# A change to a kernel

A Trainium2 kernel in raw Bass. Each change is traced through the code before it is run; then its result is given, and at the end why.

## The inputs

From the reference program:

~~~python
D_MODEL = 1024
BATCH = 1
SEQ = 256
DEPTH = 1
CHUNK = 64
RET_HEADS = 4
RET_DK = 128
RET_DV = 256
RET_QK_WIDTH = RET_HEADS * RET_DK
RET_V_WIDTH = RET_HEADS * RET_DV
LRU_WIDTH = 1024
LRU_BLOCKS = 4
LRU_BLOCK = LRU_WIDTH // LRU_BLOCKS
LRU_CONV = 4
LRU_C = 8.0
LRU_MIN_RAD = 0.9
LRU_MAX_RAD = 0.999
D_FF = 3 * D_MODEL
FFN_CONV = 3
ROPE_BASE = 10000.0
RMS_EPS = 1e-6
GN_EPS = 1e-6
IN_SIZES = (RET_QK_WIDTH, RET_QK_WIDTH, RET_V_WIDTH, RET_V_WIDTH,
            LRU_WIDTH, LRU_WIDTH, D_MODEL, D_MODEL)
D_IN = sum(IN_SIZES)
SPLIT_POINTS = tuple(sum(IN_SIZES[:i + 1]) for i in range(len(IN_SIZES) - 1))
DEPTH_2 = 2
D_MIX = D_MODEL
GLA_HEADS = 4
GLA_DV = 64
GLA_DK = GLA_DV // 2
GLA_GATE_RANK = 16
GLA_TAU = 16.0
GLA_CHUNK = 64
CONV_CH = D_MIX // 4
CONV_WIDTH = 31
SWA_Q_HEADS = 8
SWA_KV_HEADS = 2
SWA_HEAD_DIM = 64
SWA_WINDOW = 128
SWA_BLOCK = 128
D_FF_2 = 2816
LN_EPS = 1e-5
_drawn_inputs = setup_inputs
def setup_inputs(seed=0):
    out = dict(first_inputs(seed))
    for name, value in second_inputs(seed + 1).items():
        if name != "x":
            out[name + "_2"] = value
    return out
def setup_inputs(seed=0):
    import zlib
    import numpy as np
    out = dict(_drawn_inputs(seed))
    spreads = {}
    factors = {'merge_gate_b': 8.0,
     'ret_gn_w': 4.042,
     'lru_b_r': 52.164,
     'lru_b_i': 29.375,
     'ffn_conv_b': 2.881,
     'conv_ln_b_2': 3.617,
     'lru_conv_b': 3.187,
     'norm2_w': 2.786}
    for name, (base, spread) in spreads.items():
        noise = np.random.default_rng([zlib.crc32(name.encode()), seed]).standard_normal(out[name].shape)
        drawn = base * np.exp(spread * noise) if base else spread * noise
        out[name] = __import__('jax').numpy.asarray(drawn.astype(out[name].dtype))
    for name, factor in factors.items():
        out[name] = (out[name] * factor).astype(out[name].dtype)
    return out
~~~

## The kernel

This version passes the check below. Parts that the changes do not touch are left out, as marked.

~~~python
from contextlib import ExitStack
import numpy as np
import concourse.bass as bass
from concourse import mybir
F32 = mybir.dt.float32
F32R = mybir.dt.float32r
I32 = mybir.dt.int32
U8 = mybir.dt.uint8
ACT = mybir.ActivationFunctionType
ALU = mybir.AluOpType
AX = mybir.AxisListType.X
P = 128
T = 256
TT = T // P
D = 1024
KT = D // P
UC = 256
FT = UC // P
NS = 3
# ... lines 20 to 22 left out
LAYERS = 2
SWH, SWD = 8, 64
# ... lines 25 to 27 left out
LEV = 8
# ... lines 29 to 40 left out
U1_END = U1_DOWN + 12
UL_DOWN = NF2
UL_MIX = NF2 + 12
UL_WOUT = UL_MIX + 9
UL_UP_B = UL_WOUT + 4
UL = UL_UP_B + NF2 + 12
# ... lines 47 to 53 left out
G1_END = G1_UP + NF1
GL = 9
NG = NF2 // 2
# ... lines 57 to 63 stand in the diff
WIDE_ORDER = ((0, 0), (1, 0), (0, 1), (1, 1))
# ... lines 65 to 71 stand in the diff
def tail_passes(units):
    both, last = units[:-HELD], units[-HELD:]
    return [(c, t) for c in both for t in range(TT)] + [(c, t) for t in range(TT) for c in last]
# ... lines 75 to 90 left out
DONE, USED = pass_counts()
# ... lines 92 to 102 left out
def tables():
# ... lines 104 to 116 left out
        after = (a[:, None] > mid[None, :]) & (a[:, None] <= a[None, :])
        before = (a[:, None] > a[None, :]) & (a[:, None] <= mid[None, :])
# ... lines 119 to 125 left out
    alibi = np.where((d >= 0) & (d < P), -d, -1e30)
# ... lines 127 to 132 left out
    names, at, parts = {}, 0, []
# ... lines 134 to 138 left out
    return names, np.concatenate(parts, axis=1), near.transpose(1, 0, 2).reshape(P, -1).astype(np.float32)
# ... lines 140 to 142 left out
def after(eng, s, n, e=0):
# ... lines 144 to 147 left out
def build(nc, io, out):
    with ExitStack() as ctx:
        def sb(name, shape, dt=F32, scope=ctx):
            return scope.enter_context(nc.sbuf_tensor(name, shape, dt))
        def sem(name):
            return ctx.enter_context(nc.semaphore(name))
# ... lines 154 to 161 left out
        raw = [sb(f"raw{s}", [P, KT, UC]) for s in range(NS)]
        w_hi = [sb(f"w_hi{s}", [P, KT, UC], F32R) for s in range(NS)]
        w_lo = [sb(f"w_lo{s}", [P, KT, UC], F32R) for s in range(NS)]
        keep = sb("keep", [P, NKEEP])
        def const(name):
            return keep[:, COLS[name][0]:COLS[name][1]]
        ident, means, headsel = const("ident"), const("means"), const("headsel")
# ... lines 169 to 173 left out
        var4, rs4 = sb("var4", [P, 4]), sb("rs4", [P, 4])
        r_sq = sb("r_sq", [P, 2])
        rb = sb("rb", [P, T])
# ... lines 177 to 180 left out
        sink_row = sb("sink_row", [1, LAYERS * 16])
        sinks = sb("sinks", [P, LAYERS, 16])
# ... lines 183 to 205 left out
        th, hb, ab = (sb(n, [P, m, T], scope=ff) for n, m in (("th", NS), ("hb", 4), ("ab", NS)))
        gu = sb("gu", [P, NS, 2, T], scope=ff)
        ff.close()
        m2 = ExitStack()
        ek = sb("ek", [P, 2, TT, LEV, P], scope=m2)
        qg, kg = sb("qg", [P, T], scope=m2), sb("kg", [P, T], scope=m2)
        vg = sb("vg", [P, TT, 256], scope=m2)
        s_gla = sb("s_gla", [P, TT, GH, P], scope=m2)
# ... lines 214 to 233 stand in the diff
        psm = ctx.enter_context(nc.psum_tensor("psm", [P, 4, 512], F32))
        ps7 = ctx.enter_context(nc.psum_tensor("ps7", [P, 512], F32))
        raw_loaded = [sem(f"raw_loaded{s}") for s in range(NS)]
        w_hi_ready, w_split, unit_used = sem("w_hi_ready"), sem("w_split"), sem("unit_used")
        rg_done, group_evac = sem("rg_done"), sem("group_evac")
        psm_full, psm_free, ps7_full, ps7_free, stat_full = (sem(n) for n in (
            "psm_full", "psm_free", "ps7_full", "ps7_free", "stat_full"))
# ... lines 241 to 263 left out
        near_done, og_sq, yc_ready, yc_sq, silu_in, silu_th, glu_th, gr_th = (sem(n) for n in (
            "near_done", "og_sq", "yc_ready", "yc_sq", "silu_in", "silu_th", "glu_th", "gr_th"))
        up_ready, tap_product, dve_tap, ring_sum, ss_ready, ss_exp, p_ready = (sem(n) for n in (
# ... lines 267 to 286 left out
        RING_SUMS = len(RING_TAPS) - 1
        def x_count(i, t, h):
            return 4 * i + 2 * t + h + 1
        def pair2(bank):
            return bank.rearrange("p (a b) -> p a b", a=2)
        block = ctx.enter_context(nc.Block())
        @block.sync
        def _(sp):
            def fill(c, halves):
                s = c % NS
                if c >= NS:
                    sp.wait_ge(w_split, c - NS + 1)
# ... lines 299 to 317 left out
            cols = [at + UC * i for at, m in ((0, 2), (512, 2), (1024, 4), (3072, 4), (4096, 4), (2048, 4))
# ... lines 319 to 357 left out
            for l in range(LAYERS):
# ... lines 359 to 374 left out
                sp.wait_ge(psm_full, PSM_1 + PSM_L * l + PSM_CROSS + 1)
# ... lines 376 to 383 left out
        def _(pool):
# ... lines 385 to 400 left out
            def power_heads(n):
                done["head"] += 1
                pool.wait_ge(var8_ready, done["head"])
# ... lines 404 to 409 left out
            for l in range(LAYERS):
                tile_roots(True, True)
                g_mix = G1_END + GL * l
# ... lines 413 to 425 stand in the diff
                        if k > 1:
# ... lines 427 to 434 stand in the diff
                    nc.gpsimd.tensor_tensor(
# ... lines 436 to 446 stand in the diff
                tile_roots(True, True)
                tile_roots(True, l < LAYERS - 1)
        @block.scalar
        def _(act):
# ... lines 451 to 456 left out
            def link(ins):
                count["chain"] += 1
                ins.then_inc(act_chain, 1)
                act.wait_ge(act_chain, count["chain"])
            def loads(c):
                return 32 * (c // NS + 1 + sum(q <= c and q % NS == c % NS for q in QUERY_UNITS))
            def hi(c):
# ... lines 464 to 467 left out
                if c >= NS:
                    act.wait_ge(unit_used, USED[c - NS])
                n = 16 if c in GATE_UNITS else UC
                nc.scalar.activation(w_hi[s][:, :, 0:n], raw[s][:, :, 0:n], ACT.Copy).then_inc(w_hi_ready, 1)
            def norm_hi():
                for k in range(KT):
                    count["normed"] += 1
                    act.wait_ge(normed, count["normed"])
                    nc.scalar.activation(a_hi[:, k, :], hn[:, k, :], ACT.Copy).then_inc(a_hi_ready, 1)
            def y_square(c, t, n, scale, ready=None):
                act.wait_ge(*(ready or (unit_used, DONE[c, t])))
# ... lines 479 to 494 left out
            def turned_hi(i, t, group, col):
                for h in range(2):
                    act.wait_ge(xt_full, x_count(i, t, h))
                    for k in range(4 * h, 4 * h + 4):
                        at = k % 4 * P
                        ins = nc.scalar.activation(a_hi[:, k, t * P:t * P + P], xt_bank(t, h)[:, at:at + P], ACT.Identity,
                                                   scale=vecs[:, group, col + k:col + k + 1])
                    ins.then_inc(a_hi_ready, 1)
            def operand_hi(dst, src, ready, used=0):
                act.wait_ge(*ready)
                if used:
                    act.wait_ge(unit_used, USED[used - 1])
                nc.scalar.activation(dst, src, ACT.Copy).then_inc(op_hi_ready, 1)
# ... lines 508 to 512 left out
            act.dma_start(sink_row[:, :], io["sink_row"]).then_inc(small_loaded, 16)
# ... lines 514 to 523 left out
            for u in range(4):
                hi(u + 2)
                act.wait_ge(unit_used, USED[u])
                for half in range(2):
                    to, of = 64 * half, 64 * (1 - half)
                    nc.scalar.activation(qk_sw[to:to + 64, 2 * u:2 * u + 2, :], pair2(stream[u % 3][of:of + 64, :]),
                                         ACT.Copy).then_inc(swapped, 1)
# ... lines 531 to 534 left out
            nc.scalar.activation(sin2[:, :], ang[:, 0, :], ACT.Sin, scale=const("sgn")).then_inc(trig_ready, 1)
# ... lines 536 to 544 left out
            for k in range(KT):
                nc.scalar.activation(xc[:, k, :], xl[:, k, 3:3 + T], ACT.Identity,
                                     bias=vecs[:, 0, V1["lconv_b"] + k:V1["lconv_b"] + k + 1],
                                     scale=vecs[:, 0, V1["lconv_w"] + 24 + k:V1["lconv_w"] + 25 + k]).then_inc(lru_conv0, 1)
# ... lines 549 to 553 left out
            for n in range(4):
# ... lines 555 to 557 left out
                nc.scalar.activation(g_ret[:, 2 * n:2 * n + 2, :], pair2(stream[u % 3][:, :]), ACT.Tanh,
                                     scale=0.5).then_inc(act_gate, 1)
# ... lines 560 to 617 left out
            def hidden_hi(j):
                act.wait_ge(group_evac, G1_UP + j + 1)
                nc.scalar.activation(h_hi[:, j, :], hb[:, j % 3, :], ACT.Copy).then_inc(h_hi_ready, 1)
            def gelu_tanh(j):
                act.wait_ge(cube_ready, j + 1)
                nc.scalar.activation(th[:, j % 3, :], cub[:, j % 3, :], ACT.Tanh, scale=SQ2PI * GELU_C).then_inc(th_ready, 1)
            for j in range(NF1):
                act.wait_ge(unit_used, USED[U1_UP + j])
                nc.scalar.activation(cg[:, j % 3, :], stream[(G1_UP + j) % 3][:, 0:T], ACT.Identity,
                                     bias=vecs[:, 1, V1B["fconv_b"] + j:V1B["fconv_b"] + j + 1],
                                     scale=vecs[:, 1, V1B["fconv_w"] + 2 * NF1 + j:V1B["fconv_w"] + 2 * NF1 + j + 1]
# ... lines 629 to 633 left out
                nc.scalar.activation(cub[:, j % 3, :], cg[:, j % 3, :], ACT.Square).then_inc(csq_ready, 1)
# ... lines 635 to 653 left out
            def ffn(c0, f):
                def pair_hi(g):
                    act.wait_ge(ht_full, NG * f + g + 1)
                    nc.scalar.activation(h_hi[:, 2 * g:2 * g + 2, :], pair2(h_bank(g)), ACT.Copy).then_inc(h_hi_ready, 1)
                for j in range(NF2):
                    g = j // 2
                    if j % 2:
                        for t in range(TT):
                            act.wait_ge(unit_used, DONE[c0 + j, t])
                            act.wait_ge(rstd_ready, root_count(norm_of(f), False, t))
                            nc.scalar.activation(th_t[:, 2 * (g % 2) + t, :], up_bank(g, t)[:, 0:UC], ACT.Tanh,
                                                 scale=rs4[:, 2 + t:3 + t]).then_inc(th_ready, 1)
# ... lines 666 to 678 left out
            def between(i, last, scale, group=None, col=None, next_scale=None):
# ... lines 680 to 684 left out
                y_square(last, 1, 1, scale)
                if group is not None:
                    x_square(i, 0, next_scale)
                hi(last + 3)
                if group is not None:
                    turned_hi(i, 1, group, col)
# ... lines 691 to 697 stand in the diff
                made = {"n": 0}
                def products(to):
                    act.wait_ge(up_ready, l + 1)
                    for n in range(made["n"], to):
                        tap, slot = RING_TAPS[n], RING_SLOTS[n]
                        earlier = [q for q in range(n) if RING_SLOTS[q] == slot]
                        if earlier:
                            act.wait_ge(ring_sum, RING_SUMS * l + ring_sum_of(earlier[-1]))
                        for f in range(2):
                            at = VL["conv_w"] + 2 * tap + f
                            ins = nc.scalar.activation(ring[slot][:, f, :], up[:, f, tap:tap + T], ACT.Identity,
                                                       scale=vecs[:, 2 + l, at:at + 1])
                        ins.then_inc(tap_product, 1)
# ... lines 711 to 720 stand in the diff
                    ins.then_inc(ss_exp, 1)
                def turned_probabilities(b, banks):
                    act.wait_ge(pt_full, 2 * l + b + 1)
                    for m, at in enumerate((8 * b, 8 * b + 4, 2 * SWH + 4 * b)):
                        ins = nc.scalar.activation(pt[:, at:at + 4, :], banks[m].rearrange("p (n i) -> p n i", n=4), ACT.Copy)
                    ins.then_inc(pt_free, 1)
                hi(cm + 3)
                act.wait_ge(ps7_full, ps70 + PS7_Z + 1)
                link(nc.scalar.activation(lg[:, 0, :], ps7[:, 0:T], ACT.Abs))
                link(nc.scalar.activation(lg[:, 0, :], lg[:, 0, :], ACT.Exp, scale=-1.0))
                nc.scalar.activation(lg[:, 0, :], lg[:, 0, :], ACT.Ln, bias=one[:, 0:1]).then_inc(ez_ready, 1)
                hi(cm + 4)
                act.wait_ge(lev_ready, l + 1)
                for t in range(TT):
                    for m in range(2):
                        ins = nc.scalar.activation(ek[:, 0, t, 4 * m:4 * m + 4, :],
                                                   psm[:, 2 * t + m, :].rearrange("p (n i) -> p n i", n=4), ACT.Exp)
                    ins.then_inc(e_ready, 1)
                hi(cm + 5)
# ... lines 740 to 768 stand in the diff
                act.wait_ge(silu_in, l + 1)
                nc.scalar.activation(th2[:, :, :], yc[:, :, :], ACT.Tanh).then_inc(silu_th, 1)
                operand_hi(b_hi[:, 2:4, :], hn[:, 2:4, :], op(op0 + 2))
# ... lines 772 to 789 left out
        def _(dve):
# ... lines 791 to 797 left out
            def link(ins):
                after(dve, dve_chain, mark(ins), chain["e"])
            def lo(c):
                if c >= TOTAL_UNITS:
                    return
# ... lines 803 to 810 stand in the diff
                count["op_lo"] += 1
                dve.wait_ge(op_hi_ready, count["op_lo"])
                V.tensor_tensor(dst, src, hi_part.bitcast(F32), ALU.subtract).then_inc(op_split, 1)
            def inv_rms(p7):
                dve.wait_ge(ps7_full, p7 + 1)
                V.tensor_copy(rb[:, :], ps7[:, T:2 * T]).then_inc(ps7_free, 1)
                dve.wait_ge(ps7_free, p7 + 1)
            def normalise(group, col):
                def lo_tile(k):
                    dve.wait_ge(a_hi_ready, k + 1)
                    V.tensor_tensor(a_lo[:, k, :], hn[:, k, :], a_hi[:, k, :].bitcast(F32),
                                    ALU.subtract).then_inc(a_split, 1)
                for k in range(KT):
                    V.scalar_tensor_tensor(out=hn[:, k, :], in0=psm[:, k // 2, k % 2 * T:k % 2 * T + T],
                                           scalar=vecs[:, group, col + k:col + k + 1],
                                           in1=rb[:, :], op0=ALU.mult, op1=ALU.mult).then_inc(normed, 1)
# ... lines 827 to 830 left out
            def turned_lo(i, t, group, col):
                for h in range(2):
                    dve.wait_ge(a_hi_ready, KT + x_count(i, t, h))
                    for k in range(4 * h, 4 * h + 4):
                        at, tok = k % 4 * P, slice(t * P, t * P + P)
                        V.scalar_tensor_tensor(out=a_lo[:, k, tok], in0=xt_bank(t, h)[:, at:at + P],
                                               scalar=vecs[:, group, col + k:col + k + 1],
                                               in1=a_hi[:, k, tok].bitcast(F32), op0=ALU.mult,
                                               op1=ALU.subtract).then_inc(a_split, 1)
# ... lines 840 to 846 left out
            def add_half(c, t, n):
                dve.wait_ge(unit_used, DONE[c, t])
# ... lines 849 to 894 left out
            for u in range(4):
                lo(u + 2)
                dve.wait_ge(swapped, 2 * u + 2)
                V.tensor_copy(qk_raw[:, 2 * u:2 * u + 2, :], pair2(stream[u % 3][:, :])).then_inc(group_evac, 1)
# ... lines 899 to 1094 left out
            for j in range(NF1):
# ... lines 1096 to 1099 left out
                bank, c = stream[(G1_UP + j) % 3], cg[:, j % 3, :]
# ... lines 1101 to 1144 left out
            def ffn(c0, f, i):
# ... lines 1146 to 1152 left out
                def pair_lo(g):
                    dve.wait_ge(h_hi_ready, NF1 + NG * f + g + 1)
                    V.tensor_tensor(h_lo[:, 2 * g:2 * g + 2, :], pair2(h_bank(g)), h_hi[:, 2 * g:2 * g + 2, :].bitcast(F32),
                                    ALU.subtract).then_inc(h_split, 1)
# ... lines 1157 to 1195 left out
            for l in range(LAYERS):
                c0, g0 = U1_END + UL * l, G1_END + GL * l
                psm0, ps70, st0 = PSM_1 + PSM_L * l, PS7_1 + PS7_L * l, ST_1 + ST_L * l
# ... lines 1199 to 1201 left out
                cm, gm = c0 + UL_MIX, g0
                at = ffn(c0, 2 * l, N_L + 3 * l)
                between(N_L + 3 * l, cm - 1, at, group, 16, RMS_EPS)
                def bank(n):
                    return stream[(gm + n) % 3]
                def conv(n, to):
                    dve.wait_ge(up_ready, l + 1)
                    for n in range(n, to):
                        tap = DVE_TAPS[n]
                        if n:
                            dve.wait_ge(dve_tap, len(DVE_TAPS) * l + n)
                        for f in range(2):
                            x, w = up[:, f, tap:tap + T], vec("conv_w", 2 * tap + f)
                            if n == 0:
                                ins = V.tensor_scalar(yc[:, f, :], x, w, vec("conv_b", f), ALU.mult, ALU.add)
                            else:
                                ins = V.scalar_tensor_tensor(out=yc[:, f, :], in0=x, scalar=w, in1=yc[:, f, :],
                                                             op0=ALU.mult, op1=ALU.add)
                        ins.then_inc(dve_tap, 1)
                def gla_scores(t):
                    dve.wait_ge(zeroed, 2 * l + 1)
                    dve.wait_ge(psm_full, psm0 + PSM_GLA + t + 1)
                    V.tensor_copy(s_gla[0:64, t, :, 64:P], psm[0:64, :, 0:64])
                    for level in range(1, LEV):
                        ins = V.copy_predicated(s_gla[:, t, :, 0:64], masks[:, level - 1:level, :].broadcast_to([P, GH, 64]),
                                                psm[:, :, 64 * level:64 * level + 64])
                        if level < LEV - 1:
                            link(ins)
                    ins.then_inc(psm_free, 1)
                def window_scores(b):
# ... lines 1232 to 1239 stand in the diff
                def read_pair(n, dst, scale):
                    dve.wait_ge(unit_used, USED[cm + n])
                    V.scalar_tensor_tensor(out=dst, in0=pair2(bank(n)[:, :]), scalar=scale, in1=over2(rb[:, :]),
# ... lines 1243 to 1257 stand in the diff
                                    mx_half(3, b).rearrange("p (n o) -> p n o", o=1).broadcast_to([P, 8, P]),
                                    ALU.mult).then_inc(p_ready, 1)
                inv_rms(ps70 + PS7_RB)
# ... lines 1261 to 1266 stand in the diff
                dve.wait_ge(unit_used, USED[cm + 1])
# ... lines 1268 to 1273 stand in the diff
                    dve.wait_ge(e_ready, TT * l + t + 1)
                    V.tensor_tensor(qe[:, t, :, :], ek[:, 0, t, :, :],
                                    qg[:, t * P:t * P + P].rearrange("p (o i) -> p o i", o=1).broadcast_to([P, LEV, P]),
                                    ALU.mult).then_inc(qe_ready, 1)
                lo(cm + 5)
                read_pair(3, th2[:, :, :], 1.0)
                dve.wait_ge(zeroed, 2 * l + 2)
                dve.wait_ge(group_evac, gm + 3)
# ... lines 1282 to 1317 stand in the diff
                V.scalar_tensor_tensor(out=gr[:, :, :], in0=th2[:, :, :], scalar=1.0, in1=gr[:, :, :],
                                       op0=ALU.add, op1=ALU.mult).then_inc(gate_ready, 1)
                dve.wait_ge(ps7_full, ps70 + PS7_GBC + 1)
                for f in range(2):
                    ins = V.scalar_tensor_tensor(out=og[:, f, :], in0=og[:, f, :], scalar=vec("gla_g", f),
                                                 in1=ps7[:, f * T:f * T + T], op0=ALU.mult, op1=ALU.mult)
                ins.then_inc(ps7_free, 1)
                dve.wait_ge(ps7_free, ps70 + PS7_GBC + 1)
# ... lines 1326 to 1337 stand in the diff
                dve.wait_ge(ring_sum, RING_SUMS * (l + 1))
                V.tensor_tensor(yc[:, :, :], yc[:, :, :], y_pool, ALU.add).then_inc(yc_ready, 1)
                dve.wait_ge(conv_full, 2 * l + 1)
                dve.wait_ge(yc_ready, l + 1)
                V.tensor_tensor(yc[:, :, :], yc[:, :, :], over2(cbank[:, T:2 * T]), ALU.subtract).then_inc(centred, 1)
                dve.wait_ge(stat_full, st0 + ST_CVAR + 1)
                V.tensor_scalar(var2[:, :], cbank[:, 0:2], LN_EPS, None, ALU.add).then_inc(centred_var, 1)
                lo(cm + 12)
# ... lines 1346 to 1380 left out
        def _(pe):
            passed = {"n": 0}
            def mm(dst, lhs, rhs, start, stop):
                return nc.tensor.matmul(dst, lhs, rhs, start=start, stop=stop, skip_group_check=True)
            def split_unit(c):
                pe.wait_ge(w_split, c + 1)
            def end_pass(ins, c, t=0):
                passed["n"] += 1
                assert DONE[c, t] == passed["n"], (c, t)
                ins.then_inc(unit_used, 1)
# ... lines 1391 to 1404 left out
            def token_major(s, dst, col, width, at, begin, tiles=range(TT)):
                for t in tiles:
                    to = dst[:, at + t * width:at + t * width + width]
                    tok = slice(t * P, t * P + P)
                    for k in range(KT):
                        w = slice(col, col + width)
                        mm(to, a_hi[:, k, tok], w_hi[s][:, k, w], begin and t == 0 and k == 0, False)
                        mm(to, a_lo[:, k, tok], w_hi[s][:, k, w], False, False)
                        ins = mm(to, a_hi[:, k, tok], w_lo[s][:, k, w], False, t == TT - 1 and k == KT - 1)
                return ins
# ... lines 1415 to 1426 left out
            def deep_pass(c, t, hi_t, lo_t, ks, first, last, ready, between):
# ... lines 1428 to 1430 left out
                for n in range(2):
                    cols = slice(512 * n, 512 * n + 512)
# ... lines 1433 to 1564 left out
            def down(c0, nf, split, f, next_turn):
                for c, t in tail_passes(range(c0, c0 + 12)):
# ... lines 1567 to 1570 left out
                    wide_pass(c, t, y_bank(t, n), h_hi, h_lo, range(4 * kg, min(4 * kg + 4, nf)), first, last,
                              lambda k: pe.wait_ge(h_split, split(k)))
# ... lines 1573 to 1597 left out
            for l in range(LAYERS):
                c0, g0 = U1_END + UL * l, G1_END + GL * l
                psm0, ps70 = PSM_1 + PSM_L * l, PS7_1 + PS7_L * l
# ... lines 1601 to 1603 left out
                cm, gm = c0 + UL_MIX, g0
                def bank(n):
                    return stream[(gm + n) % 3]
                def psm_ready(n):
                    pe.wait_ge(psm_free, psm0 + n)
                def cols(tile, n):
                    return tile[:, n * P:n * P + P]
                def head(tile, h):
                    return tile[GDK * h:GDK * h + GDK]
                def gla_scores(t):
# ... lines 1614 to 1627 left out
                    ins.then_inc(psm_full, 1)
                def window_scores(b):
                    psm_ready(PSM_SWA + b)
                    pe.wait_ge(e_ready, TT * (l + 1))
                    pe.wait_ge(group_evac, gm + 6 + b)
                    for n in range(4):
                        half, j = n % 2, 2 * b + n // 2
                        part = slice(SWD * half, SWD * half + SWD)
                        mm(psm[:, n, 0:T], qs[part, j, P:T], ks[part, :], True, False)
                        ins = mm(psm[:, n, T:384], qs[part, j, 0:P], ks[part, 0:P], False, True)
                    ins.then_inc(psm_full, 1)
                def probabilities(b, banks):
# ... lines 1640 to 1646 stand in the diff
                    return slice(GDV * (h % 2), GDV * (h % 2) + GDV), T * (h // 2), slice(GDV * h, GDV * h + GDV)
                def unit(u):
                    split_unit(cm + u)
                    bank_free(gm + u)
                def first_half(u, ready=None):
                    feature_major((cm + u) % NS, bank(u), BOTH[0:1], a_hi, a_lo, True, False, ready=ready)
                def second_half(u):
                    end_pass(feature_major((cm + u) % NS, bank(u), BOTH[1:2], a_hi, a_lo, False, True), cm + u)
# ... lines 1655 to 1661 left out
                pe.wait_ge(group_evac, gm + 1)
                pe.wait_ge(ps7_free, ps70 + PS7_Z)
                for t in range(TT):
                    ins = mm(cols(ps7, t), cols(glr_t[0:17, :], t), w2aug[:, l, :], t == 0, t == 1)
                ins.then_inc(ps7_full, 1)
# ... lines 1667 to 1669 left out
                pe.wait_ge(ps7_free, ps70 + PS7_Z + 1)
# ... lines 1671 to 1673 left out
                for t in range(TT):
                    g_t = cols(lg[:, 1, :], t)
                    mm(psm[:, 2 * t, :], g_t, lev[:, 0:4 * P], True, True)
                    mm(psm[:, 2 * t + 1, 0:3 * P], g_t, lev[:, 4 * P:7 * P], True, False)
                    ins = mm(psm[:, 2 * t + 1, 3 * P:4 * P], g_t, cols(lev, 7 + t), False, True)
                ins.then_inc(lev_ready, 1)
                second_half(2)
                unit(3)
                first_half(3)
                second_half(3)
# ... lines 1684 to 1694 stand in the diff
                ins.then_inc(psm_full, 1)
                unit(6)
                first_half(6)
                window_scores(0)
                second_half(6)
                unit(7)
                token_major((cm + 7) % NS, bank(7), 0, 256, 0, True, (0,))
# ... lines 1702 to 1705 left out
                pe.wait_ge(group_evac, gm + 8)
                pe.wait_ge(ps7_free, ps70 + PS7_PV)
# ... lines 1708 to 1720 left out
                ins.then_inc(ps7_full, 1)
                psm_ready(PSM_L)
                probabilities(0, [psm[:, m, :] for m in range(3)])
                def window_out():
                    for h in range(SWH):
                        f, part = h // 2, slice(SWD * (h % 2), SWD * (h % 2) + SWD)
                        half, j = h // 4, h % 4
                        slot = 4 * (j // 2) + 2 * (j % 2) + half
# ... lines 1729 to 1737 left out
                pe.wait_ge(og_sq, l + 1)
                pe.wait_ge(ps7_free, ps70 + PS7_GBC)
# ... lines 1740 to 1752 left out
                ins.then_inc(ps7_full, 1)
                pe.wait_ge(group_evac, gm + 9)
# ... lines 1755 to 1782 left out
def kernel(**inputs):
# ... lines 1784 to 1801 left out
    gate2 = np.concatenate([np.asarray(inputs["gla_w_gate2_2"]), np.asarray(inputs["gla_b_gate_2"])[:, None]], axis=1)
    sink = np.asarray(inputs["swa_sinks_2"]).reshape(LAYERS, 2, 2, 2).transpose(0, 2, 3, 1).reshape(LAYERS, 1, 8)
# ... lines 1804 to 1810 stand in the diff
        sent[name] = np.ascontiguousarray(inputs[name])
    nc = bacc.Bacc("TRN2", target_bir_lowering=False, num_devices=1)
# ... lines 1813 to 1818 left out
~~~

## The check

Each version is built for the chip and then run in the instruction-level simulator with its race detector on. The run must end, and the outputs must be finite and agree with the reference within bounds. A version can fail by a data race, a semaphore race, a deadlock, NaN or inf, wrong values, a read of memory that it has not written, or a refusal by the build. The simulator fills memory that was never written with NaN and refuses most reads of bytes that still belong to an earlier tile.

## Change 1, to the kernel above

~~~diff
--- before.py
+++ after.py
@@ -57,7 +57,7 @@
 PSM_SC, PSM_O, PSM_MEAN, PSM_VAR, PSM_1 = range(5)
 (PSM_GLA, PSM_CROSS, PSM_SWA, PSM_L) = (0, 2, 3, 5)
 PS7_N0, PS7_SINK, PS7_1 = range(3)
-(PS7_RB, PS7_Z, PS7_PV, PS7_GBC, PS7_L) = range(5)
+(PS7_RB, PS7_Z, PS7_V, PS7_PV, PS7_GBC, PS7_L) = range(6)
 ST_RMEAN, ST_RVAR, ST_1 = range(3)
 (ST_GLA, ST_CVAR, ST_L) = range(3)
 DOWN_KG = ((0, 1, 2, 3, 4, 5), (5, 0, 1, 2, 3, 4))
@@ -65,7 +65,7 @@
 MIX_ROWS = (0, 2, 3, 1)
 HELD = 3
 GATE_UNITS = [U1_END + UL * l + UL_MIX for l in range(LAYERS)]
-DVE_TAPS = (3, 7, 11, 15, 19, 23, 27)
+DVE_TAPS = (2, 5, 8, 11, 14, 17, 20, 23, 26, 29)
 RING_TAPS = tuple(tap for tap in range(TAPS) if tap not in DVE_TAPS)
 RING_SLOTS = tuple(n % 10 if n < 14 else (1, 5, 8, 9)[n % 4] for n in range(len(RING_TAPS)))
 LAST_SHARED = max(n for n, s in enumerate(RING_SLOTS) if s not in (1, 5, 8, 9))
@@ -214,20 +214,22 @@
         s_cross = sb("s_cross", [P, GH, P], scope=m2)
         pt = sb("pt", [P, 24, P], scope=m2)
         vs = sb("vs", [P, TT, P], scope=m2)
-        ss = sb("ss", [P, SWH, 384], scope=m2)
+        ss = sb("ss", [P, SWH, 3 * (P + 1)], scope=m2)
         mx = sb("mx", [P, 4, 16], scope=m2)
         up = sb("up", [P, 2, T + TAPS - 1], scope=m2)
         yc, yc_ring = (sb(n, [P, 2, T], scope=m2) for n in ("yc", "yc_ring"))
         gr, og, th2, sq2 = (sb(n, [P, 2, T], scope=m2) for n in ("gr", "og", "th2", "sq2"))
         m2.close()
         cg, cub = gu[:, :, 0, :], gu[:, :, 1, :]
+        def keys(slot, n):
+            return ss[:, slot, n * (P + 1):n * (P + 1) + P]
         def mx_half(row, b):
             return mx[:, row, 8 * b:8 * b + 8]
         th_t = gu[:, :, :, :].rearrange("p s a n -> p (s a) n")
         qe = sq[:, :, :].rearrange("p (t a) (b i) -> p t (a b) i", t=TT, b=2)
-        lg, qs, ca, ks = (pt[:, a:a + 2 * n, :].rearrange("p (n b) i -> p n (b i)", b=2)
-                          for a, n in ((0, 5), (10, 4), (18, 2), (22, 1)))
-        ks = ks[:, 0, :]
+        lg, qs, ca = (pt[:, a:a + 2 * n, :].rearrange("p (n b) i -> p n (b i)", b=2)
+                      for a, n in ((0, 5), (10, 4), (18, 2)))
+        ks, v_t = sq2[:, 0, :], sq2[:, 1, :]
         y_pool = hn[:, 4:6, :]
         ring = [*(even[:, n] for n in range(RING)), *(odd[:, n] for n in range(RING)), yc_ring[:, :, :], hn[:, 6:8, :]]
         stream = [ctx.enter_context(nc.psum_tensor(f"stream{n}", [P, 512], F32)) for n in range(3)]
@@ -413,13 +415,6 @@
                 pool.wait_ge(group_evac, g_mix + 1)
                 nc.gpsimd.memset(s_gla[:, :, :, 0:64], 0.0).then_inc(zeroed, 1)
                 nc.gpsimd.memset(up[:, :, 0:TAPS - 1], 0.0).then_inc(zeroed, 1)
-                cm = U1_END + UL * l + UL_MIX
-                def split(c):
-                    s = c % NS
-                    pool.wait_ge(w_hi_ready, c + 1)
-                    pool.wait_ge(w_split, c)
-                    nc.gpsimd.tensor_tensor(w_lo[s][:, :, :], raw[s][:, :, :], w_hi[s][:, :, :].bitcast(F32),
-                                            ALU.subtract).then_inc(w_split, 1)
                 def ring_sums(first, to):
                     for k in range(first, to + 1):
                         pool.wait_ge(tap_product, len(RING_TAPS) * l + k + 1)
@@ -427,8 +422,6 @@
                             pool.wait_ge(ring_sum, RING_SUMS * l + k - 1)
                         nc.gpsimd.tensor_tensor(y_pool, ring[RING_SLOTS[0]] if k == 1 else y_pool, ring[RING_SLOTS[k]],
                                                 ALU.add).then_inc(ring_sum, 1)
-                split(cm + 3)
-                split(cm + 4)
                 for t in range(TT):
                     pool.wait_ge(group_evac, g_mix + 2)
                     pool.wait_ge(e_ready, TT * l + t + 1)
@@ -436,11 +429,9 @@
                         ek[:, 1, t], ek[:, 0, t],
                         kg[:, t * P:t * P + P].rearrange("p (o i) -> p o i", o=1).broadcast_to([P, LEV, P]),
                         ALU.mult).then_inc(ke_ready, 1)
-                split(cm + 6)
-                ring_sums(1, 16)
-                split(cm + 9)
+                ring_sums(1, 17)
                 power_heads(8)
-                ring_sums(17, RING_SUMS)
+                ring_sums(18, RING_SUMS)
                 pool.wait_ge(centred_var, l + 1)
                 nc.gpsimd.tensor_tensor(rstd2[:, :], var2[:, :], mhalf[:, 0:1].broadcast_to([P, 2]),
                                         ALU.pow).then_inc(conv_rstd, 1)
@@ -691,7 +682,7 @@
                     x_square(i, 1, next_scale)
             for l in range(LAYERS):
                 c0, g0 = U1_END + UL * l, G1_END + GL * l
-                ps70, op0 = PS7_1 + PS7_L * l, 7 + 2 * l
+                psm0, ps70, op0 = PSM_1 + PSM_L * l, PS7_1 + PS7_L * l, 7 + 2 * l
                 ffn(c0, 2 * l)
                 cm, gm = c0 + UL_MIX, g0
                 between(N_L + 3 * l, cm - 1, 1 / 16, 2 + l, 16, 1 / 32)
@@ -711,10 +702,9 @@
                     made["n"] = to
                 def softmax_rows(b):
                     for n in range(8):
-                        yield 8 * b + n, ss[:, 4 * b + n % 4, 0:T] if n < 4 else ss[:, 4 * b + n % 4, T:384]
+                        yield 8 * b + n, ss[:, 4 * b + n % 4, 0:2 * P + 1] if n < 4 else ss[:, 4 * b + n % 4, 2 * P + 1:3 * P + 2]
                 def exponentials(b):
                     act.wait_ge(ss_ready, 2 * l + b + 1)
-                    nc.scalar.activation(mx_half(2, b), mx_half(2, b), ACT.Exp)
                     for n, scores in softmax_rows(b):
                         ins = nc.scalar.activation(scores, scores, ACT.Exp, bias=mx[:, 3, n:n + 1],
                                                    accum_out=mx[:, 0, n:n + 1])
@@ -740,29 +730,39 @@
                 act.wait_ge(group_evac, gm + 4)
                 nc.scalar.activation(th2[:, :, :], th2[:, :, :], ACT.Tanh, scale=0.5).then_inc(glu_th, 1)
                 hi(cm + 6)
-                products(4)
+                products(5)
                 hi(cm + 7)
-                products(8)
+                products(9)
+                act.wait_ge(ps7_full, ps70 + PS7_V + 1)
+                nc.scalar.activation(vs[:, :, :], ps7[:, 0:T].rearrange("p (t n) -> p t n", t=TT), ACT.Copy).then_inc(ps7_free, 1)
+                act.wait_ge(psm_full, psm0 + PSM_CROSS + 1)
+                nc.scalar.activation(s_cross[:, :, :], psm[:, :, 0:P], ACT.Copy).then_inc(psm_free, 1)
                 hi(cm + 8)
                 products(17)
                 exponentials(0)
+                act.wait_ge(unit_used, USED[cm + 7])
+                act.wait_ge(group_evac, gm + 7)
+                for t in range(TT):
+                    ins = nc.scalar.activation(vg[:, t, :], stream[(gm + 7) % 3][:, t * T:t * T + T], ACT.Identity,
+                                               scale=rs4[:, 2 + t:3 + t])
+                ins.then_inc(group_evac, 1)
                 hi(cm + 9)
                 products(19)
                 exponentials(1)
-                act.wait_ge(ps7_free, ps70 + PS7_PV + 1)
-                nc.scalar.activation(sq2[:, :, :], og[:, :, :], ACT.Square).then_inc(og_sq, 1)
+                act.wait_ge(ps7_full, ps70 + PS7_PV + 1)
+                nc.scalar.activation(sq2[:, :, :], pair2(ps7[:, :]), ACT.Square).then_inc(og_sq, 1)
+                nc.scalar.activation(og[:, :, :], pair2(ps7[:, :]), ACT.Copy).then_inc(ps7_free, 1)
                 turned_probabilities(0, [psm[:, m, :] for m in range(3)])
                 hi(cm + 10)
                 turned_probabilities(1, [psm[:, 3, :], stream[2][:, :], stream[0][:, :]])
                 act.wait_ge(group_evac, gm + 9)
                 nc.scalar.activation(th2[:, :, :], gr[:, :, :], ACT.Tanh, scale=0.5).then_inc(gr_th, 1)
-                products(20)
+                products(len(RING_TAPS))
                 hi(cm + 11)
                 act.wait_ge(ring_sum, RING_SUMS * l + ring_sum_of(LAST_SHARED))
                 operand_hi(b_hi[:, 0:2, :], hn[:, 0:2, :], op(op0 + 1))
                 for m in range(2):
                     operand_hi(b_hi[:, 4 + 2 * m:6 + 2 * m, :].rearrange("p f n -> p (f n)"), stream[m][:, :], (pv_full, l + 1))
-                products(len(RING_TAPS))
                 act.wait_ge(centred, l + 1)
                 nc.scalar.activation(th2[:, :, :], yc[:, :, :], ACT.Square).then_inc(yc_sq, 1)
                 hi(cm + 12)
@@ -803,8 +803,6 @@
                 s = c % NS
                 dve.wait_ge(w_hi_ready, c + 1)
                 n = 16 if c in GATE_UNITS else UC
-                if any(c - n in GATE_UNITS for n in (5, 7, 10)):
-                    dve.wait_ge(w_split, c)
                 V.tensor_tensor(w_lo[s][:, :, 0:n], raw[s][:, :, 0:n], w_hi[s][:, :, 0:n].bitcast(F32),
                                 ALU.subtract).then_inc(w_split, 1)
             def operand_lo(dst, src, hi_part):
@@ -1232,8 +1230,10 @@
                     dve.wait_ge(psm_full, psm0 + PSM_SWA + b + 1)
                     for n in range(4):
                         head = (n % 2) * 4 + 2 * b + n // 2
-                        ins = V.scalar_tensor_tensor(out=ss[:, 4 * b + n, :], in0=const("alibi"), scalar=2.0 ** -(head + 1),
-                                                     in1=psm[:, n, 0:384], op0=ALU.mult, op1=ALU.add)
+                        ins = V.scalar_tensor_tensor(
+                            out=ss[:, 4 * b + n, :].rearrange("p (n i) -> p n i", n=3)[:, :, 0:P],
+                            in0=const("alibi").rearrange("p (n i) -> p n i", n=3), scalar=2.0 ** -(head + 1),
+                            in1=psm[:, n, 0:384].rearrange("p (n i) -> p n i", n=3), op0=ALU.mult, op1=ALU.add)
                     ins.then_inc(psm_free, 1)
                 def over2(ap):
                     return ap.rearrange("p (o n) -> p o n", o=1).broadcast_to([P, 2, T])
@@ -1243,15 +1243,16 @@
                                            op0=ALU.mult, op1=ALU.mult).then_inc(group_evac, 1)
                 def softmax_shift(b):
                     dve.wait_ge(psm_free, psm0 + PSM_SWA + b + 1)
-                    V.tensor_reduce(mx[:, 0, 8 * b:8 * b + 4], ss[:, 4 * b:4 * b + 4, 0:T], AX, ALU.max)
-                    link(V.tensor_reduce(mx[:, 0, 8 * b + 4:8 * b + 8], ss[:, 4 * b:4 * b + 4, T:384], AX, ALU.max))
-                    sink = sinks[:, l, 8 * b:8 * b + 8]
-                    link(V.tensor_tensor(mx_half(1, b), mx_half(0, b), sink, ALU.max))
-                    V.tensor_tensor(mx_half(2, b), sink, mx_half(1, b), ALU.subtract)
-                    V.tensor_scalar(mx_half(3, b), mx_half(1, b), -1.0, None, ALU.mult).then_inc(ss_ready, 1)
+                    V.tensor_reduce(mx[:, 0, 8 * b:8 * b + 4], ss[:, 4 * b:4 * b + 4, 0:2 * P + 1], AX, ALU.max)
+                    link(V.tensor_reduce(mx[:, 0, 8 * b + 4:8 * b + 8], ss[:, 4 * b:4 * b + 4, 2 * P + 1:3 * P + 2], AX, ALU.max))
+                    V.tensor_scalar(mx_half(3, b), mx_half(0, b), -1.0, None, ALU.mult).then_inc(ss_ready, 1)
+                def sink_columns():
+                    for n in range(2):
+                        ins = V.tensor_copy(ss[:, :, P + n * (P + 1):P + n * (P + 1) + 1],
+                                            sinks[:, l, 0:SWH].rearrange("p (s o) -> p s o", o=1))
+                    link(ins)
                 def softmax_scale(b):
                     dve.wait_ge(ss_exp, 2 * l + b + 1)
-                    link(V.tensor_tensor(mx_half(0, b), mx_half(0, b), mx_half(2, b), ALU.add))
                     link(V.reciprocal(mx_half(3, b), mx_half(0, b)))
                     dve.wait_ge(ke_ready, TT * (l + 1))
                     V.tensor_tensor(ek[:, 0, b, :, :], ident.rearrange("p (o i) -> p o i", o=1).broadcast_to([P, 8, P]),
@@ -1261,6 +1262,7 @@
                 dve.wait_ge(pool_init, 4)
                 dve.wait_ge(unit_used, USED[cm])
                 V.tensor_tensor(glr_t[0:16, :], bank(0)[0:16, 0:T], rb[0:16, :], ALU.mult).then_inc(group_evac, 1)
+                lo(cm + 3)
                 dve.wait_ge(ez_ready, l + 1)
                 V.scalar_tensor_tensor(out=lg[:, 1, :], in0=ps7[:, 0:T], scalar=0.0, in1=lg[:, 0, :],
                                        op0=ALU.min, op1=ALU.subtract).then_inc(ps7_free, 1)
@@ -1268,6 +1270,8 @@
                 V.scalar_tensor_tensor(out=qg[:, :], in0=bank(1)[:, 0:T], scalar=GDK ** -0.5, in1=rb[:, :],
                                        op0=ALU.mult, op1=ALU.mult)
                 V.tensor_tensor(kg[:, :], bank(1)[:, T:2 * T], rb[:, :], ALU.mult).then_inc(group_evac, 1)
+                sink_columns()
+                lo(cm + 4)
                 read_pair(2, ca[:, :, :], 0.5)
                 for t in range(TT):
                     dve.wait_ge(group_evac, gm + 2)
@@ -1282,36 +1286,28 @@
                 dve.wait_ge(glu_th, l + 1)
                 V.scalar_tensor_tensor(out=up[:, :, TAPS - 1:TAPS - 1 + T], in0=th2[:, :, :], scalar=1.0,
                                        in1=ca[:, :, :], op0=ALU.add, op1=ALU.mult).then_inc(up_ready, 1)
+                lo(cm + 6)
                 gla_scores(0)
-                dve.wait_ge(unit_used, USED[cm + 4])
-                V.tensor_tensor(ks[:, :], bank(4)[:, 0:T], rb[:, :], ALU.mult)
-                for t in range(TT):
-                    ins = V.tensor_scalar(vs[:, t, :], bank(4)[:, T + t * P:T + t * P + P], rs4[:, 2 + t:3 + t], None, ALU.mult)
-                ins.then_inc(group_evac, 1)
+                read_pair(4, sq2[:, :, :], 1.0)
                 gla_scores(1)
                 lo(cm + 7)
                 read_pair(5, qs[:, 0:2, :], SWD ** -0.5)
-                dve.wait_ge(psm_full, psm0 + PSM_CROSS + 1)
-                V.tensor_copy(s_cross[:, :, :], psm[:, :, 0:P]).then_inc(psm_free, 1)
                 lo(cm + 8)
                 window_scores(0)
                 softmax_shift(0)
                 read_pair(6, qs[:, 2:4, :], SWD ** -0.5)
+                conv(0, 2)
                 window_scores(1)
                 softmax_shift(1)
-                dve.wait_ge(unit_used, USED[cm + 7])
-                for t in range(TT):
-                    ins = V.tensor_scalar(vg[:, t, :], bank(7)[:, t * T:t * T + T], rs4[:, 2 + t:3 + t], None, ALU.mult)
-                ins.then_inc(group_evac, 1)
                 softmax_scale(0)
-                conv(0, 1)
-                dve.wait_ge(ps7_full, ps70 + PS7_PV + 1)
-                V.tensor_copy(og[:, :, :], pair2(ps7[:, :])).then_inc(ps7_free, 1)
+                lo(cm + 9)
+                conv(2, 4)
+                dve.wait_ge(group_evac, gm + 8)
                 read_pair(8, gr[:, :, :], 1.0)
                 softmax_scale(1)
                 dve.wait_ge(stat_full, st0 + ST_GLA + 1)
                 V.tensor_scalar(var8[:, :], ps7[:, 0:8], RMS_EPS, None, ALU.add).then_inc(var8_ready, 1)
-                conv(1, 4)
+                conv(4, 6)
                 lo(cm + 10)
                 dve.wait_ge(group_evac, gm + 9)
                 dve.wait_ge(gr_th, l + 1)
@@ -1326,12 +1322,12 @@
                 dve.wait_ge(gate_ready, l + 1)
                 V.scalar_tensor_tensor(out=hn[:, 0:2, :], in0=og[:, :, :], scalar=0.5, in1=gr[:, :, :],
                                        op0=ALU.mult, op1=ALU.mult).then_inc(op_ready, 1)
-                conv(4, 6)
+                conv(6, 8)
                 operand_lo(b_lo[:, 0:2, :], hn[:, 0:2, :], b_hi[:, 0:2, :])
                 for m in range(2):
                     operand_lo(b_lo[:, 4 + 2 * m:6 + 2 * m, :].rearrange("p f n -> p (f n)"), stream[m][:, :],
                                b_hi[:, 4 + 2 * m:6 + 2 * m, :].rearrange("p f n -> p (f n)"))
-                conv(6, 7)
+                conv(8, 10)
                 lo(cm + 11)
                 cbank = stream[2]
                 dve.wait_ge(dve_tap, len(DVE_TAPS) * (l + 1))
@@ -1640,7 +1636,7 @@
                     pe.wait_ge(p_ready, 2 * l + b + 1)
                     for n in range(12):
                         slot, key, at = (n // 2, n % 2, n // 2) if n < 8 else (n - 8, 2, n - 4)
-                        ins = mm(cols(banks[n // 4], n % 4), cols(ss[:, 4 * b + slot, :], key), ek[:, 0, b, at, :],
+                        ins = mm(cols(banks[n // 4], n % 4), keys(4 * b + slot, key), ek[:, 0, b, at, :],
                                  n % 4 == 0, n % 4 == 3)
                     ins.then_inc(pt_full, 1)
                 def value(h):
@@ -1684,11 +1680,16 @@
                 unit(4)
                 first_half(4)
                 gla_scores(0)
-                end_pass(token_major((cm + 4) % NS, bank(4), P, P, T, False), cm + 4)
+                second_half(4)
                 unit(5)
                 first_half(5)
                 gla_scores(1)
                 second_half(5)
+                pe.wait_ge(group_evac, gm + 5)
+                pe.wait_ge(ps7_free, ps70 + PS7_V)
+                for t in range(TT):
+                    ins = nc.tensor.transpose(cols(ps7, t), cols(v_t, t), ident)
+                ins.then_inc(ps7_full, 1)
                 psm_ready(PSM_CROSS)
                 for h in range(GH):
                     ins = mm(psm[:, h, 0:P], head(ek[:, 1, 0, LEV - 1, :], h), head(qe[:, 1, LEV - 1, :], h), True, True)
@@ -1804,7 +1805,7 @@
     sent = {
         "table": TABLE, "masks": MASKS, "vec_rows": vec_rows.reshape(P, -1),
         "gate2": np.ascontiguousarray(gate2.transpose(1, 0, 2)).reshape(17, -1),
-        "sink_row": np.ascontiguousarray(np.concatenate([sink[..., :4], sink[..., :4], sink[..., 4:], sink[..., 4:]], axis=-1)).reshape(1, -1),
+        "sink_row": np.ascontiguousarray(np.concatenate([sink, sink], axis=-1)).reshape(1, -1),
     }
     for name in ("x", "positions", "w_in", "w_ret_o", "lru_w_r", "lru_w_i", "w_lru_o", "w_out", "ffn_w_up", "ffn_w_down",
                  "ffn_w_gate_2", "ffn_w_up_2", "ffn_w_down_2", "w_in_2", "w_out_2", "norm_f_w", "norm_g_2"):
~~~

### Trace

1. Hunks in order.
- `PS7_V` is inserted, so `PS7_L` becomes 5.
- `DVE_TAPS` goes from 7 to 10 taps, so `RING_TAPS` is 21 and `RING_SUMS` 20.
- `ss` rows grow from 384 to 387 floats. `keys()` is new, and `ks` moves from `pt` to `sq2[:,0]`, with `v_t` at `sq2[:,1]`.
- Pool loses `split` for cm+3, 4, 6 and 9, and its ring sums now break at 17.
- ACT gains the `vs`, `s_cross`, `vg` and `og` evacuations, a softmax without the separate sink exponential, and new product counts.
- DVE gains `lo(cm+3/4/6/9)` and `sink_columns`, loses the moved evacuations, and has its `conv` respread.
- PE makes unit 4 feature-major, then transposes V through `ps7`.
- The host's sink row changes order.

2. Sink layout. A row of 387 is three groups of 129: key 0 at 0..127, spare 128, key 1 at 129..256, spare 257, key 2 at 258..385, pad 386. `sink_columns` writes 128 and 257. The rows are `0:257` and `257:386`, so each holds exactly one sink. Is the order of sinks the same? Formerly entry 8b+n held `sink[4b+n%4]`. Now slot 4b+n%4 receives `sinks[:, l, slot]` from `[sink, sink]`, the same value. The strided write in `window_scores` takes `[:, :, 0:P]` of each 129 and leaves both spares alone. Column 386 is read by nobody. `keys(slot, 2)` spans 258..385, which is right.

3. Softmax order. `sink_columns` ends with `link(ins)`, so it completes before either `tensor_reduce`. The maximum goes to `mx` row 0, is linked, and is negated into row 3 with `ss_ready`. ACT overwrites row 0 through `accum_out` only after `ss_ready`. The accumulated sum already contains exp(sink−max), so dropping the row 2 addition preserves the denominator. In layer 1 the exponentiated sinks are rewritten. DVE had waited for `ss_exp` and PE reads only `keys`, so no reader of the spares remains.

4. Ring slots. For n = 10..20 the slots are 0,1,2,3,8,9,1,5,8,9,1. The earlier users of n=16, 18, 19 and 20 are 11, 14, 15 and 16. Could `products(21)` wait on a sum behind `power_heads`? Its largest need is sum 16, inside `ring_sums(1,17)`. Sum 17 needs product count 18, supplied by `products(19)`. Sums 18..20 follow `products(21)`. No circle. `LAST_SHARED` is 13, ahead of both. The body of `ring_sum_of` is left out; sum k consumes slot entry k.

5. DVE taps: ranges 0–2, 2–4, 4–6, 6–8 and 8–10 cover ten. The largest slice is 29:285 of 286. Each tap after the first waits for `dve_tap` to reach 10l+n, so the in-place `yc` update is ordered.

6. Weight splits. DVE now runs `lo` for cm+3, 4, 5, 6, 7, 8, 9, 10 in order, so `w_split` has one incrementer here and the removed ordering wait has no job. `w_lo[s]` is free because `hi(c)` waits `USED[c-NS]` before `w_hi_ready`, on which `lo` waits.
Does an early `lo` hang? `lo(cm+3)` needs `hi(cm+3)`, which ACT issues before its Z wait. `lo(cm+4)` needs `hi(cm+4)` after Ln, and DVE has already passed `ez_ready`. `lo(cm+6)` needs the ACT step after `glu_th`, also passed. `lo(cm+8)` needs ACT through V and CROSS; PE reaches those after `read_pair(4)` and `gla_scores(1)`, which DVE has issued. `lo(cm+9)` needs `exponentials(0)` and `vg`; `vg` needs `USED[cm+7]` and evacuation 7, `read_pair(6)`, earlier on DVE. Closed.

7. Unit 4 and V. `second_half(4)` completes the feature-major pair, and `read_pair(4)` scales both halves by `rb` into `sq2`, evacuation 5. PE waits `gm + 5` and `ps7_free` at base+2 (RB and Z freed), then transposes two 128×128 fp32 blocks into `ps7[:,0:256]`. The result is token-major, matching `vs[:, t, :]`. The PSUM page of the Trainium skill says `first_mm` clears only bits and not data, so the second transpose does not harm the first. ACT is a legal PSUM reader and writes SBUF `vs`. Who reads `vs` early? PE waits for `ps7_free` at base+3 before PV, and that third free is this ACT copy.

8. `ps7_free` has two incrementing engines. Could counts be met out of order? Z's free (DVE) precedes V's full, since PE waits for it. V's free (ACT) precedes PV's full through base+3. PV's free precedes the PE wait on `PS7_GBC`, base+4. GBC's free follows that. Each increment is chained.

9. `psm_free` likewise. The two GLA frees are DVE, and CROSS waits for them. The CROSS free is ACT's `s_cross` copy, and `window_scores(0)` on PE waits for three frees. The same wait makes `s_cross` complete before PE uses it. While ACT reads all four `psm` banks, DVE is past `gla_scores(1)` and not yet in `window_scores(0)`, whose `psm_full` PE raises only after this free, so no bank conflict arises.

10. `og`. `og_sq` is signalled before ACT copies `og`. Could PE overwrite `ps7` before the copy? After `og_sq`, PE also waits `ps7_free` at `ps70 + PS7_GBC`, reached only by that copy. DVE reads `og` after the GBC full, so it sees it complete.

11. `sq2` reuse. ACT overwrites `ks` and `v_t` with the squares after the PV full. `window_scores(0)` and the transposes precede PV in PE order. `window_scores(1)` stands in left-out lines, yet must precede `psm_ready(PSM_L)`, printed directly after PV's increment; the TensorE page states that matmuls complete in program order.

12. `group_evac`. ACT waits gm+7 before its increment, DVE waits gm+8 before `read_pair(8)`, and PE waits gm+8 before PV. The sequence is single-file. `vg` takes `t*T` slices of width 256, right. For `rs4`, ACT's chain passes through DVE's `zeroed` wait, which Pool raised after `tile_roots`. The internals are left out, but evacuation 7 carries that order to ACT.

13. Space: `ss` adds 96 bytes per partition in a reused scope. The total cannot be formed.

14. Weighing. The riskiest new access is ACT's reading of `ps7` for `og` after it has signalled `og_sq`; `pe.wait_ge(ps7_free, ps70 + PS7_GBC)` closes it. Values, counts and wait order all agree, so the forecast is a pass, with left-out alias and readiness lines as the remaining doubt.

Verdict before the run: it passes the check (chance of passing: 81 in 100).

### Result

The version passed the check. It also gave the right result on a Trainium2 chip.

## Why change 1 passed

A near version read memory that it had not written, or went out of bounds:

~~~text
RuntimeError: Attempt to read data for sbuf tensor ss (id: 71) accessed memory that's potentially conflicting with
  - h_lo (line 151, 
~~~

From that version to this one:

~~~diff
--- before.py
+++ after.py
@@ -703,5 +703,5 @@
                 def softmax_rows(b):
                     for n in range(8):
-                        yield 8 * b + n, ss[:, 4 * b + n % 4, 0:2 * P + 1] if n < 4 else ss[:, 4 * b + n % 4, 2 * P + 1:]
+                        yield 8 * b + n, ss[:, 4 * b + n % 4, 0:2 * P + 1] if n < 4 else ss[:, 4 * b + n % 4, 2 * P + 1:3 * P + 2]
                 def exponentials(b):
                     act.wait_ge(ss_ready, 2 * l + b + 1)
@@ -1245,5 +1245,5 @@
                     dve.wait_ge(psm_free, psm0 + PSM_SWA + b + 1)
                     V.tensor_reduce(mx[:, 0, 8 * b:8 * b + 4], ss[:, 4 * b:4 * b + 4, 0:2 * P + 1], AX, ALU.max)
-                    link(V.tensor_reduce(mx[:, 0, 8 * b + 4:8 * b + 8], ss[:, 4 * b:4 * b + 4, 2 * P + 1:], AX, ALU.max))
+                    link(V.tensor_reduce(mx[:, 0, 8 * b + 4:8 * b + 8], ss[:, 4 * b:4 * b + 4, 2 * P + 1:3 * P + 2], AX, ALU.max))
                     V.tensor_scalar(mx_half(3, b), mx_half(0, b), -1.0, None, ALU.mult).then_inc(ss_ready, 1)
                 def sink_columns():
~~~

The easiest place to break is the new padding in `ss`. A row is `3 * (P + 1)`, 387 floats. `window_scores` writes only `[:, :, 0:P]` of each group of 129, and `sink_columns` fills columns 128 and 257, so column 386 has no writer.

This version reads `0:2 * P + 1` (0 to 256) and `2 * P + 1:3 * P + 2` (257 to 385). The three key groups and both sinks are inside; 386 is outside.

The near version ended the second slice with `2 * P + 1:`, in the DVE `tensor_reduce` and in the ACT exponential, so both took in 386. Its message names a read of `ss` conflicting with `h_lo`: the byte had no `ss` write and still counted as the earlier tile's. The failing read is likely the `tensor_reduce`, since `ss_ready` comes after it. The rule comes from the check: most reads of bytes still belonging to an earlier tile are refused, as this one was.

The early sink write is ordered too: `dve.wait_ge(unit_used, USED[cm + 1])` stands before `sink_columns()`, so PE is past the feed-forward passes that read `h_lo`. The moved evacuations hold by counted waits, such as `pe.wait_ge(ps7_free, ps70 + PS7_GBC)` for the `og` copy.

The trace in hindsight. One detail of step 4 is false: sum 18 waits for product count 19, which `products(19)` supplies, so only sums 19 and 20 need `products(21)`; its finding of no circle stands. Step 2 decided it: the ranges `0:257` and `257:386` each hold one sink, and "Column 386 is read by nobody", which is what the near version violated. Step 14 ranked the `og` copy as riskiest; that closes as stated, but the near run points to the padding. The trace did not ask whether `sink_columns` could overwrite `h_lo` too early; the `USED[cm + 1]` wait answers it.

Step 12 on `rs4`, step 11 on `window_scores(1)`, step 4 on `ring_sum_of` and step 13's total rested on left-out lines. The simulator pass settles these for the check; the separate chip result shows right values there.

To carry over. When a row is padded so that extra columns sit between blocks, list which columns each write fills, and check that every open-ended slice stops before a column that nobody writes.
